# A change to a kernel

A Trainium2 kernel in Tile. Each change is traced through the code before it is run; then its result is given, and at the end why.

## The inputs

From the reference program:

~~~python
D_MODEL = 1024
BATCH = 1
SEQ = 128
DEPTH = 2
DEC_BATCH = 1
DEC_SEQ = 256
PAST_LEN = 128
GRID_W = 64
DN_HEADS = D_MODEL // 128
DN_DK = 128
DN_DV = 128
DN_CHUNK = 64
CONV_K = 3
SC_WIDTH = D_MODEL
ATT_HEADS = D_MODEL // 128
ATT_KV_HEADS = ATT_HEADS // 4
HEAD_DIM = 128
Q_BLOCK = 128
ROPE_THETA = 10000.0
MLP_HIDDEN = 4 * D_MODEL
N_BRANCH = 3
RMS_EPS = 1e-6
IN_SIZES = (DN_HEADS * DN_DK, DN_HEADS * DN_DK, DN_HEADS * DN_DV, DN_HEADS * DN_DV, 2 * DN_HEADS, 2 * DN_HEADS, SC_WIDTH, SC_WIDTH, SC_WIDTH, ATT_HEADS * HEAD_DIM, ATT_KV_HEADS * HEAD_DIM, ATT_KV_HEADS * HEAD_DIM, N_BRANCH * D_MODEL)
IN_TOTAL = sum(IN_SIZES)
kernel_name = "hybrid_flow_prefix_trunk_step"
~~~

The reference program's inputs, by name, type and shape:

~~~text
x_prompt: float32 [1, 128, 1024]
x_sample: float32 [1, 256, 1024]
cache_k: float32 [1, 2, 128, 2, 128]
cache_v: float32 [1, 2, 128, 2, 128]
state_dn: float32 [1, 2, 2, 8, 128, 128]
c: float32 [1, 1024]
c_ctx: float32 [1024]
w_mod: float32 [2, 1024, 6144]
b_mod: float32 [2, 6144]
g_pre_mix: float32 [2, 1024]
g_post_mix: float32 [2, 1024]
g_pre_mlp: float32 [2, 1024]
g_post_mlp: float32 [2, 1024]
w_in: float32 [2, 1024, 11808]
w_conv_dn: float32 [2, 3, 3072]
a_log: float32 [2, 2, 8]
dt_bias: float32 [2, 2, 8]
g_dn_out: float32 [2, 128]
w_conv_sc: float32 [2, 3, 1024]
g_q: float32 [2, 128]
g_k: float32 [2, 128]
w_br_dn: float32 [2, 1024, 1024]
w_br_sc: float32 [2, 1024, 1024]
w_br_att: float32 [2, 1024, 1024]
w_out: float32 [2, 1024, 1024]
w_mlp_up: float32 [2, 1024, 4096]
w_mlp_down: float32 [2, 4096, 1024]
~~~

## The kernel

This version passes the check below. Parts that the changes do not touch are left out, as marked.

~~~python
from contextlib import ExitStack
import numpy as np
import concourse.bass as bass
import concourse.tile as tile
from concourse import mybir
F32 = mybir.dt.float32
F32R = mybir.dt.float32r
AF = mybir.ActivationFunctionType
ALU = mybir.AluOpType
AX = mybir.AxisListType
ADD, SUB, MUL = ALU.add, ALU.subtract, ALU.mult
P = 128
L = 2
H = 8
T = 384
EPS = 1e-6
STREAMS = ((0, 128), (128, 384))
CW = 1024
W_DK, W_DQ, W_DV, W_SB, W_SCG, W_SX, W_MG = 0, 8, 16, 24, 32, 40, 48
W_BRDN, W_BRSC, W_BRATT, W_OUT, W_UP, W_DOWN = 72, 80, 88, 96, 104, 136
NW = 168
KPARTS = ((0, 1, 2), (3, 4, 5), (6, 7))
HALVES = ((0, 1, 2, 3), (4, 5, 6, 7))
RATE_A = 4
SHARE = 3
RATE_B = 2
# ... lines 27 to 29 left out
PSUM_TAGS = ("mm", "ax")
DRAM_TAGS = ("scr", "xd")
class Recorder:
    def __init__(self):
        self.ops, self.cls, self.hold = [], "bg", None
        self.tag, self.cap = {}, {}
        self.acc, self.masks, self.uses, self.first, self.lastpe = {}, {}, {}, {}, {}
    def region(self, ap):
        if self.tag[ap.tensor.name] in DRAM_TAGS:
            return 0, 1, 1
# ... lines 40 to 50 left out
        return self.masks[key]
    def record(self, eng, real, method, a, k):
        op = Op()
        op.i, op.eng, op.call, op.a, op.k, op.cls = len(self.ops), eng, getattr(real, method), a, k, self.cls
        outs, ins = [], []
# ... lines 56 to 62 left out
        op.deps, op.need, op.tiles = {}, [], set()
        op.cost = cost(op, method, outs, ins, self.tag)
        op.outs = [v.tensor.name for v in outs]
        op.ins = [v.tensor.name for v in ins]
        for v, w in [(v, 0) for v in ins] + [(v, 1) for v in outs]:
            name = v.tensor.name
            if name.startswith("in_") or name.startswith("out_"):
                continue
            if name not in self.acc:
                assert w, (name, method)
                self.acc[name], self.uses[name] = [], 0
                op.need.append(name)
                self.first[name] = op
            elif self.first[name] is not op:
                op.deps.setdefault(self.first[name], False)
            if name not in op.tiles:
                op.tiles.add(name)
                self.uses[name] += 1
            p0, p1, m = self.region(v)
            ps = self.tag[name] in PSUM_TAGS
            keep = []
            for o, q0, q1, mm, ww in self.acc[name]:
                hit = (w or ww) and o is not op and (
                    (p0 < q1 and q0 < p1 and m & mm) or (ps and o.eng != eng))
                if hit:
                    op.deps[o] = True
                if not (hit and w and p0 <= q0 and q1 <= p1 and not (mm & ~m)):
                    keep.append((o, q0, q1, mm, ww))
            if ps and w and eng == "PE":
                if name in self.lastpe and self.lastpe[name] is not op:
                    op.deps.setdefault(self.lastpe[name], False)
                self.lastpe[name] = op
            keep.append((op, p0, p1, m, w))
            self.acc[name] = keep
        if eng == "SP" and self.cls == "bg" and self.hold:
            op.deps.setdefault(self.hold, False)
        self.ops.append(op)
        return op
class Pool:
    def __init__(self, rec, tc, es, name, bufs=1, **k):
        self.rec, self.bufs = rec, bufs
        self.pool = es.enter_context(tc.tile_pool(name=name, bufs=bufs, **k))
    def tile(self, shape, dt, tag=None, name=None, bufs=None):
        tag, bufs = tag or name, bufs or self.bufs
        t = self.pool.tile(shape, dt, tag=tag, name=name, bufs=bufs)
        self.rec.tag[t.tensor.name] = tag
        assert self.rec.cap.setdefault(tag, bufs) == bufs, tag
        return t
class Eng:
    def __init__(self, rec, name, real):
        self.rec, self.name, self.real = rec, name, real
    def __getattr__(self, method):
        return lambda *a, **k: self.rec.record(self.name, self.real, method, a, k)
def isap(v):
    return type(v).__name__ == "AP"
def size(ap):
    n = 1
    for _, c in ap.ap[1:]:
        n *= c
    return n
def cost(op, method, outs, ins, tag):
    n = max(size(v) for v in outs[:1] + ins)
    ps = any(tag.get(v.tensor.name) in PSUM_TAGS for v in outs + ins)
    if op.eng == "PE":
        n = size(outs[0])
        if "tile_position" in op.k:
            return 40.0 + n / 2.4
        if method == "transpose":
            return n * 2 / 2.4 + 3
        if ins[0].dtype == F32R and n >= 256:
            return n / 2.4 + 3
        return max(312.0 if n < 32 else 164.0, n * 4 / 2.4 + 3)
    if op.eng == "ACT":
        c = 51 + n * 0.833 + (0 if ps else 42)
        c += 93 * sum(isap(op.k.get(x)) for x in ("bias", "scale")) + 93 * (method == "mul")
        return c + (93 if "accum_out" in op.k else 0)
    if op.eng == "DVE":
        if method == "reciprocal":
            return 69 + 6.25 * n
        fast = method in ("tensor_scalar", "tensor_copy") and not ps
        sc = sum(isap(op.k.get(x)) for x in ("scalar", "scalar1", "scalar2"))
        return 69 + n * 1.042 * (0.5 if fast else 1) + 58 * sc
    if op.eng == "POOL":
        if method == "memset":
            return 35 + n * 0.833
        if method == "affine_select":
            return 160 + n * 0.83
        if method == "tensor_copy":
            return 120 + n * 3.34
        return (150 + n * 2.1) if op.k.get("op") != ALU.pow else 300 + 165 * n
    return max(56.0, n * outs[0].shape[0] * 4 / 360.0)
LAT = {("PE", "ACT"): 197, ("PE", "DVE"): 196, ("PE", "POOL"): 220, ("PE", "SP"): 200,
# ... lines 155 to 157 left out
def latency(a, b, true):
    if a == "SP":
        return 908.0
    if a == b:
        return 127.0 if a == "DVE" and true else 0.0
    return float(LAT[a, b])
def schedule(rec, par):
# ... lines 165 to 167 left out
    for o in ops:
        o.left = len(o.deps) + len(o.need)
        o.ready = 0.0
        o.prio = o.i - par["off"].get((o.eng, o.cls), 0)
        for d in o.deps:
            users[d.i].append(o)
# ... lines 174 to 189 left out
    def enable(o):
        heapq.heappush(future[o.eng], (o.ready, o.prio, o.i))
    def grant(tg):
        q, f = queue[tg], free[tg]
        while q and f:
            t = heapq.heappop(f)
            o, _ = q.pop()
            o.ready = max(o.ready, t)
            o.left -= 1
            if o.left == 0:
                enable(o)
# ... lines 201 to 205 left out
    done = 0
# ... lines 207 to 276 left out
NAMES = {}
PAR = {"off": {**{(e, "crit"): 4000 for e in ("PE", "ACT", "DVE", "POOL")}, ("PE", "gemm"): -1500, ("ACT", "w"): 300, ("DVE", "w"): 300, ("SP", "w"): 300}, "margin": 300.0, "gmargin": 0.0}
def run_schedule(rec):
    order = schedule(rec, PAR)
    print("PREDICTED", max(o.end for o in order) / 1e3, "ops", len(order))
    return order
def build(tc, aps):
    nc = tc.nc
    rec = Recorder()
    PE, ACT, DVE, POOL, SP = (Eng(rec, n, r) for n, r in (
        ("PE", nc.tensor), ("ACT", nc.scalar), ("DVE", nc.vector), ("POOL", nc.gpsimd), ("SP", nc.sync)))
# ... lines 288 to 299 left out
    def trt(name="tr"):
        return tr.tile([P, T], F32, tag="tr", name=name)
    def mmtile():
        return pmm.tile([P, 512], F32, tag="mm", name="mm")
    def axtile():
        return pax.tile([P, 512], F32, tag="ax", name="ax")
    ident = const.tile([P, P], F32, name="ident")
    ones = const.tile([P, P], F32, name="ones")
    utri = const.tile([P, P], F32, name="utri")
    ltri = const.tile([P, P], F32, name="ltri")
    sel = const.tile([P, 3, 3], F32, name="sel")
    delta = const.tile([P, 2, 3, 32], F32, name="delta")
    rc = const.tile([P, 2, P], F32, name="rc")
    rs = const.tile([P, 2, P], F32, name="rs")
    mhalf = const.tile([P, 48], F32, name="mhalf")
    xe = const.tile([P, 2, 3, P], F32, name="xe")
    csil = const.tile([P, 8, 32], F32, name="csil")
    bmod = const.tile([P, L, 6, 8], F32, name="bmod")
    gn = const.tile([P, L, 4, 8], F32, name="gn")
    mod = const.tile([P, L, 6, 2, 8], F32, name="mod")
    gpre = const.tile([P, L, 2, 2, 8], F32, name="gpre")
    gpost = const.tile([P, L, 2, 2, 8], F32, name="gpost")
    cdn = const.tile([P, L, 24, 3], F32, name="cdn")
    csc = const.tile([P, L, 8, 3], F32, name="csc")
    gdn = const.tile([P, L], F32, name="gdn")
    gqc = const.tile([P, L], F32, name="gqc")
    alog = const.tile([P, L, 16], F32, name="alog")
    dtb = const.tile([P, L, 16], F32, name="dtb")
    h_hi = [hp.tile([P, T], F32R, tag=f"hh{k}", name=f"hh{k}") for k in range(8)]
    h_lo = [hp.tile([P, T], F32R, tag=f"hl{k}", name=f"hl{k}") for k in range(8)]
    xt = [hp.tile([P, T], F32, tag=f"xt{k}", name=f"xt{k}") for k in range(8)]
    ot = [hp.tile([P, T], F32, tag=f"ot{k}", name=f"ot{k}") for k in range(8)]
    a_hi = [hp.tile([P, T], F32R, tag=f"ah{k}", name=f"ah{k}") for k in range(8)]
    a_lo = [hp.tile([P, T], F32R, tag=f"al{k}", name=f"al{k}") for k in range(8)]
    aacts = list(zip(a_hi, a_lo))
    S = {}
    fetched = {}
    def fetch(key):
        rec.cls = "w"
        fetch_(key)
        rec.cls = "bg"
    def fetch_(key):
# ... lines 342 to 353 left out
        raw = wp.tile([P, CW], F32, tag="wr", name="wr", bufs=4)
# ... lines 355 to 358 left out
        hi = wp.tile([P, CW], F32R, tag="wh", name="wh")
        lo = wp.tile([P, CW], F32R, tag="wl", name="wl")
        ACT.copy(hi[:, :n], raw[:, :n])
        DVE.tensor_tensor(out=lo[:, :n], in0=raw[:, :n], in1=hi[:, :n].bitcast(F32), op=SUB)
        fetched[key] = (hi, lo)
    def rsqrt(src, n, tag):
        y = sm.tile([P, n], F32, tag=tag + "y", name=tag + "y", bufs=2)
        t = sm.tile([P, n], F32, tag=tag + "t", name=tag + "t", bufs=2)
        POOL.tensor_tensor(out=y, in0=src, in1=mhalf[:, :n], op=ALU.pow)
        DVE.tensor_tensor(out=t, in0=y, in1=y, op=MUL)
        DVE.tensor_tensor(out=t, in0=t, in1=src, op=MUL)
        DVE.tensor_scalar(out=t, in0=t, scalar1=-0.5, scalar2=1.5, op0=MUL, op1=ADD)
        DVE.tensor_tensor(out=y, in0=y, in1=t, op=MUL)
        return y
    def rsqrt_pool(mean):
        m, y, t = (sm.tile([P, 3], F32, tag="np_" + n, name="np_" + n, bufs=2) for n in "myt")
        POOL.tensor_scalar(out=m, in0=mean, scalar1=0.0, scalar2=EPS, op0=ALU.max, op1=ADD)
        POOL.tensor_tensor(out=y, in0=m, in1=mhalf[:, :3], op=ALU.pow)
        POOL.tensor_tensor(out=t, in0=y, in1=y, op=MUL)
        POOL.tensor_tensor(out=t, in0=t, in1=m, op=MUL)
        POOL.tensor_scalar(out=t, in0=t, scalar1=-0.5, scalar2=1.5, op0=MUL, op1=ADD)
        POOL.tensor_tensor(out=y, in0=y, in1=t, op=MUL)
        return y
    def tok_means(ps, col, *srcs):
        n = 3 * len(srcs)
        for j, src in enumerate(srcs):
            for t in range(3):
                PE.matmul(ps[:, col:col + 3], lhsT=src[:, t * P:(t + 1) * P], rhs=sel[:, t, :],
                          start=3 * j + t == 0, stop=3 * j + t == n - 1)
    def bcast(y):
        rb = axtile()
        for t in range(3):
            PE.matmul(rb[:, t * P:(t + 1) * P], lhsT=y[:, t:t + 1].to_broadcast([P, P]), rhs=ident,
                      start=True, stop=True)
        return rb
    def split(k, src):
        ACT.copy(a_hi[k], src)
        POOL.tensor_tensor(out=a_lo[k], in0=src, in1=a_hi[k].bitcast(F32), op=SUB)
    def fm_mm(ps, w, acts, first=True, last=True):
        hi, lo = w
        rec.cls = "gemm"
        for k, (ah, al) in enumerate(acts):
            wh, wl = hi[:, k * P:(k + 1) * P], lo[:, k * P:(k + 1) * P]
            PE.matmul(ps[:, :T], lhsT=wh, rhs=ah, start=first and k == 0, stop=False)
            PE.matmul(ps[:, :T], lhsT=wh, rhs=al, start=False, stop=False)
            PE.matmul(ps[:, :T], lhsT=wl, rhs=ah, start=False, stop=last and k == 7)
        rec.cls = "bg"
# ... lines 406 to 408 left out
    done = set()
    def X(fn, *a):
        items.append(((), lambda _: fn(*a)))
    def advance(th, n):
        for _ in range(n):
            try:
                next(th[0])
            except StopIteration:
                threads.remove(th)
                done.add(th[2])
                return False
        return True
    def PRE(keys):
        items.append((("pre",) + tuple(keys), None))
    def START(name, rate, gen, *a):
        items.append(((), lambda _: threads.append([gen(*a), rate, name])))
    def JOIN(*names):
        def run(_):
            for name in names:
                while name not in done:
                    for th in list(threads):
                        advance(th, 1)
        items.append(((), run))
    def G(keys, fn):
        items.append((tuple(keys), fn))
    def FM(l, row, acts, evac):
        def run(ch):
            ps = mmtile()
            fm_mm(ps, ch[0], acts)
            evac(ps)
        G([("w", l, row)], run)
    def TM(kind, l, g, n, evac):
        st = {}
# ... lines 442 to 463 left out
    def setup():
# ... lines 465 to 471 left out
        th = const.tile([P, 8, 2], F32, name="cth")
        cr = const.tile([P, 8, 2], F32, name="craw")
        DVE.tensor_copy(cr, csil[:, :, 0:2])
        ACT.activation(out=th, in_=cr, func=AF.Tanh, scale=0.5)
        DVE.scalar_tensor_tensor(out=th, in0=th, scalar=1.0, in1=cr, op0=ADD, op1=MUL)
        DVE.tensor_scalar(out=csil[:, :, 0:2], in0=th, scalar1=0.5, scalar2=None, op0=MUL)
    def hold():
        rec.hold = S["mm"]
    def late_consts():
        for t_, n_ in ((utri, "utri"), (ltri, "ltri"), (delta, "delta"), (rc, "rc"), (rs, "rs"), (cdn, "cdn"),
                       (csc, "csc"), (gdn, "gdn"), (gqc, "gqc")):
            SP.dma_start(t_, aps[n_])
        for t_, n_ in ((alog, "alog"), (dtb, "dtb")):
            SP.dma_start(t_, aps[n_].partition_broadcast(P))
    def modpiece(l, *pieces):
        st, m = {}, len(pieces)
        n = 256 * m
        def run_k(k):
            def run(ch):
                if k == 0:
                    st["ps"] = axtile()
                for j in range(4):
                    q, c0 = divmod(j * n, 1024)
                    S["mm"] = PE.matmul(st["ps"][32 * j:32 * j + 32, :n], lhsT=csil[:, k, :],
                                        rhs=ch[q][:, c0:c0 + n], start=k == 0, stop=k == 7, tile_position=(0, 32 * j))
                if k == 7:
                    finish()
            return run
# ... lines 500 to 521 left out
    def small(name):
        return sm.tile([P, 3], F32, tag=name, name=name, bufs=2)
    def add_to(acc, f, eng, src):
        if f:
            eng.tensor_tensor(out=acc, in0=acc, in1=src, op=ADD)
    def make_h(l, i, rb, k):
        t = trt("ht")
        DVE.tensor_tensor(out=t, in0=rb[:, :T], in1=xt[k], op=MUL)
        for c, (a, b) in enumerate(STREAMS):
            g, sh = gpre[:, l, i, c, k:k + 1], mod[:, l, 3 * i, c, k:k + 1]
            if k % 2:
                ACT.activation(out=t[:, a:b], in_=t[:, a:b], func=AF.Identity, scale=g, bias=sh)
            else:
                DVE.tensor_scalar(out=t[:, a:b], in0=t[:, a:b], scalar1=g, scalar2=sh, op0=MUL, op1=ADD)
        ACT.copy(h_hi[k], t)
        (DVE if k % 2 else POOL).tensor_tensor(out=h_lo[k], in0=t, in1=h_hi[k].bitcast(F32), op=SUB)
    def first_norm():
        acc = kqp.tile([P, T], F32, tag="QT", name="acco")
        for k in range(8):
            sq = acc if k == 0 else trt("sq")
            ACT.activation(out=sq, in_=xt[k], func=AF.Square)
            add_to(acc, k, POOL if k % 2 else DVE, sq)
        ps = axtile()
        tok_means(ps, 0, acc)
        sx = S["sx"] = small("n_sx")
        ACT.copy(sx, ps[:, 0:3])
        S["rb"] = bcast(rsqrt_pool(sx))
    def post_evac(l, i, f, src, last):
        if f == 0:
            S["acc"] = [kqp.tile([P, T], F32, tag=tg, name="acc") for tg in ("QT", "KT", "Kt")]
# ... lines 552 to 573 left out
    def residual(last):
# ... lines 575 to 591 left out
        rec.cls = "bg"
    def add_out(k, eng):
        DVE.tensor_tensor(out=ot[k], in0=S["rr"][:, :T], in1=ot[k], op=MUL)
        eng.tensor_tensor(out=xt[k], in0=xt[k], in1=ot[k], op=ADD)
    def layer(l):
        st = {}
        def pre0():
            for k in range(8):
                SP.dma_start(xt[k], aps["x"][:, k, :])
            first_norm()
        def pre_h():
# ... lines 603 to 606 left out
            else:
                residual(False)
                xd = S["xdram"] = dram.tile([P, 8, T], F32, name="xd")
# ... lines 610 to 614 left out
        def open_mixer():
            st["kq"], st["at"], st["dn"] = kqp, atp, dnp
            at = atp
            st["KTp"] = at.tile([P, 2, P], F32, name="KTp")
            st["KTs"] = at.tile([P, 2, T], F32, name="KTs")
            st["V"] = at.tile([P, 4, 2, P], F32, name="V")
            st["cq"] = at.tile([P, 2, P], F32, name="cq")
            st["sq"] = at.tile([P, 2, P], F32, name="sq")
            SP.dma_start(st["KTs"][:, :, 0:P], aps["ckT"][l])
            SP.dma_start(st["V"][:, 3], aps["cv"][l])
            gkb = st["gkb"] = at.tile([P, P], F32, name="gkb")
# ... lines 626 to 631 left out
            st["bt"] = sm.tile([P, 2, 8, 3], F32, tag="bt", name="bt")
            st["z"] = sm.tile([P, 2, 8, 3], F32, tag="z", name="z")
        def rope(dst, t1, u):
            d, a, b = (v.rearrange("p n (x h m) -> p n x h m", x=2, h=2) for v in (dst, t1, u))
            for hf in range(2):
                for n in range(dst.shape[1]):
                    DVE.tensor_tensor(out=d[:, n, :, hf], in0=a[:, n, :, hf], in1=b[:, n, :, 1 - hf], op=ADD)
        def evac_k(t, ps):
            at = st["at"]
            ss = at.tile([P, 2], F32, tag="kss", name="kss", bufs=2)
# ... lines 642 to 673 left out
        def evac_v(t, ps):
            ACT.copy(st["V"][:, t], ps[:, :256].rearrange("p (n d) -> p n d", n=2))
            DVE.tensor_tensor(out=st["z"][:, :, :, t], in0=ps[:, 256:272].rearrange("p (d h) -> p d h", d=2),
                              in1=dtb[:, l, :].rearrange("p (d h) -> p d h", d=2), op=ADD)
            if t == 0:
                SP.dma_start(aps["nv"][l], st["V"][:, 0])
        def gates():
            C = lambda n: sm.tile([P, 48], F32, tag=n, name=n)
# ... lines 682 to 697 left out
            ea = sm.tile([P, 16], F32, name="gea")
            ACT.activation(out=ea, in_=alog[:, l, :], func=AF.Exp)
            g = sm.tile([P, 16, 3], F32, name="gg")
# ... lines 701 to 719 left out
            scr = dram.tile([48, P], F32, name="scr")
            SP.dma_start(scr, row[:48, :P])
            st["scr"] = scr
        def conv(src, w, dst, c0):
            ACT.mul(dst, src, w[:, 1:2])
            for a, b in STREAMS:
                DVE.scalar_tensor_tensor(out=dst[:, a + 1:b], in0=src[:, a:b - 1], scalar=w[:, 0:1],
                                         in1=dst[:, a + 1:b], op0=MUL, op1=ADD)
                DVE.scalar_tensor_tensor(out=dst[:, a:b - 1], in0=src[:, a + 1:b], scalar=w[:, 2:3],
                                         in1=dst[:, a:b - 1], op0=MUL, op1=ADD)
        def evac_qkv(h, which):
            def run(ps):
# ... lines 732 to 736 left out
                if which < 2:
                    d = kq.tile([P, T], F32, tag="QT" if which == 0 else "KT", name="QK")
                else:
                    d = trt("vt")
                DVE.scalar_tensor_tensor(out=d, in0=th, scalar=1.0, in1=c, op0=ADD, op1=MUL)
                pt = axtile()
                for t in range(3):
                    PE.transpose(pt[:, t * P:(t + 1) * P], d[:, t * P:(t + 1) * P], ident)
                if which < 2:
                    ss = kq.tile([P, 3], F32, tag="ssq" if which == 0 else "ssk", name="ss")
# ... lines 747 to 752 left out
                if which > 0:
                    tok = kq.tile([P, 3, P], F32, tag="Kt" if which == 1 else "Vt", name="tok")
                    ACT.copy(tok.rearrange("p t d -> p (t d)"), pt[:, :T])
                    st[("", "Kt", "Vt")[which], h] = tok
            return run
        def evac_dg(g):
            def run(t, ps):
                kq = st["kq"]
                if t == 0:
                    st["sg", g] = kq.tile([P, 3, 256], F32, tag="sg", name="sg", bufs=1)
                th = trt("gth")
                ACT.activation(out=th[:, :256], in_=ps[:, :256], func=AF.Tanh, scale=0.5)
                DVE.scalar_tensor_tensor(out=st["sg", g][:, t, :], in0=th[:, :256], scalar=1.0, in1=ps[:, :256],
                                         op0=ADD, op1=MUL)
            return run
        sel3 = lambda v, h: v.rearrange("p (d h t) -> p d h t", d=2, h=8)[:, :, h, :]
        def rows(h):
            return st["scr"].rearrange("(d h t) f -> d h t f", d=2, h=8)[:, h]
        def delta_a(h):
            while ("KT", h) not in st or ("Vt", h) not in st:
                yield
            dn = st["dn"]
            W = lambda n, s, b=1: dn.tile([P] + s, F32, tag=n, name=n, bufs=b)
            KT, QT, ssk = st["KT", h], st["QT", h], st["ssk", h]
            gc, egc, bt = sel3(st["gc"], h), sel3(st["egc"], h), st["bt"][:, :, h, :]
            E = W("E", [2, 3, P], 2)
            SP.dma_start(E.rearrange("p d t f -> p d (t f)"), rows(h).rearrange("d t f -> d (t f)").partition_broadcast(P))
            kk = W("kk", [3], 2)
            DVE.tensor_scalar(out=kk, in0=ssk, scalar1=4 * EPS, scalar2=None, op0=ADD)
            rk = rsqrt(kk, 3, "rk_")
            rk2 = W("rk2", [3], 2)
            DVE.reciprocal(out=rk2, in_=kk)
            cM, cS, cV = W("cM", [2, 3], 2), W("cS", [2, 3], 2), W("cV", [2, 3], 2)
            bc = lambda v: v.unsqueeze(1).to_broadcast([P, 2, 3])
            DVE.scalar_tensor_tensor(out=cM, in0=bt, scalar=-0.5, in1=bc(rk2), op0=MUL, op1=MUL)
            DVE.scalar_tensor_tensor(out=cV, in0=bt, scalar=0.25, in1=bc(rk), op0=MUL, op1=MUL)
            DVE.tensor_tensor(out=cS, in0=cM, in1=egc, op=MUL)
            yield
            for d in range(2):
                for t in range(3):
                    ACT.activation(out=E[:, d, t, :], in_=E[:, d, t, :], func=AF.Abs, bias=gc[:, d, t:t + 1],
                                   scale=-1.0)
            ACT.activation(out=E, in_=E, func=AF.Exp, scale=-1.0)
            yield
            while h and ("nt", l, h - 1) not in done:
                yield
            pg, pq = axtile(), axtile()
            for t in range(3):
                s = slice(t * P, (t + 1) * P)
                PE.matmul(pg[:, s], lhsT=KT[:, s], rhs=KT[:, s], start=True, stop=True)
            for t in range(3):
                s = slice(t * P, (t + 1) * P)
                PE.matmul(pq[:, s], lhsT=KT[:, s], rhs=QT[:, s], start=True, stop=True)
            M = W("M", [2, 3, P])
            for d in range(2):
                for t in range(3):
                    DVE.scalar_tensor_tensor(out=M[:, d, t, :], in0=pg[:, t * P:(t + 1) * P],
                                             scalar=cM[:, d, t:t + 1], in1=E[:, d, t, :], op0=MUL, op1=MUL)
                yield
            for d in range(2):
                DVE.tensor_tensor(out=E[:, d].rearrange("p t f -> p (t f)"), in0=pq[:, :T],
                                  in1=E[:, d].rearrange("p t f -> p (t f)"), op=MUL)
            yield
            Mc, Pr = (W(n, [2, 3, 32]) for n in ("Mc", "Pr"))
            Xc = W("Xc", [2, 3, 32], 2)
            Mr = W("Mr", [3, 32])
            for q in range(4):
                s = slice(32 * q, 32 * q + 32)
                POOL.tensor_copy(Mr[s, :, ::-1], M[s, 1, :, s])
            for q in range(4):
                s = slice(32 * q, 32 * q + 32)
                POOL.tensor_copy(Mc[s, 0], M[s, 0, :, s])
            DVE.stream_shuffle(out=Mc[:, 1], in_=Mr, mask=list(range(31, -1, -1)))
            POOL.tensor_copy(Pr, delta)
            DVE.tensor_copy(Xc[:, :, :, 0], delta[:, :, :, 0])
            yield
            for q in range(4):
                s = slice(32 * q, 32 * q + 32)
                POOL.memset(M[s, 0, :, 32 * q:], 0.0)
                POOL.memset(M[s, 1, :, :32 * q + 32], 0.0)
            for d in range(2):
                sg = 1 if d == 0 else -1
                POOL.affine_select(out=E[:, d], in_=E[:, d], compare_op=ALU.is_ge, fill=0.0, base=0,
                                   pattern=[[0, 3], [sg, P]], channel_multiplier=-sg)
            yield
            f6 = lambda v: v.rearrange("p d t c -> p (d t) c")
            for i in range(1, 32):
                MB = W("MB", [2, 3, 32], 2)
                DVE.stream_shuffle(out=f6(MB)[:, :, 0:i], in_=f6(Mc)[:, :, 0:i], mask=[i] * 32)
                DVE.tensor_tensor(out=f6(Pr)[:, :, 0:i], in0=f6(MB)[:, :, 0:i], in1=f6(Xc)[:, :, 0:i], op=MUL)
                DVE.tensor_reduce(out=f6(Xc)[:, :, i], in_=f6(Pr)[:, :, 0:i + 1], axis=AX.X, op=ADD)
                yield
            st["dn", h] = (E, cS, cV, M, Xc)
        def delta_b(h):
            dn = st["dn"]
            W = lambda n, s, b=1: dn.tile([P] + s, F32, tag=n, name=n, bufs=b)
            E, cS, cV, M, Xc = st["dn", h]
            KT, QT, Kt, Vt, ssq = (st[n, h] for n in ("KT", "QT", "Kt", "Vt", "ssq"))
            edl, egl = sel3(st["edl"], h), sel3(st["egl"], h)
            for q in range(4):
                s = slice(32 * q, 32 * q + 32)
                POOL.tensor_copy(xe[s, 0, :, s], Xc[s, 0])
                POOL.tensor_copy(xe[s, 1, :, s], Xc[s, 1, :, ::-1])
            S0 = W("S0", [2, P])
            SP.dma_start(S0, aps["st"][l, h])
            Qe = W("Qe", [2, 2, P])
            SP.dma_start(Qe.rearrange("p d t f -> p d (t f)"),
                         rows(h)[:, 1:3, :].rearrange("d t f -> d (t f)").partition_broadcast(P))
            R, Rp, Y = W("R", [2, 3, P]), W("Rp", [2, 3, P]), W("Y", [2, 3, P])
            for d in range(2):
                for t in range(3):
                    ACT.mul(R[:, d, t, :], Vt[:, t, :], cV[:, d, t:t + 1])
            yield
            NT = W("NT", [2, 3, P])
            for d in range(2):
                pn = axtile()
                for t in range(3):
                    PE.matmul(pn[:, t * P:(t + 1) * P], lhsT=M[:, d, t, :], rhs=xe[:, d, t, :], start=True, stop=True)
                ACT.copy(NT[:, d].rearrange("p t f -> p (t f)"), pn[:, :T])
            done.add(("nt", l, h))
            ACT.activation(out=Qe, in_=Qe, func=AF.Exp)
            for d in range(2):
                POOL.tensor_tensor(out=Qe[:, d], in0=Qe[:, d], in1=QT[:, P:T].rearrange("p (t f) -> p t f", t=2),
                                   op=MUL)
            yield
            def solve(probs):
                pr = axtile()
                for j, (d, t) in enumerate(probs):
                    PE.matmul(pr[:, j * P:(j + 1) * P], lhsT=xe[:, d, t, :], rhs=R[:, d, t, :], start=True, stop=True)
                for j, (d, t) in enumerate(probs):
                    ACT.copy(Rp[:, d, t, :], pr[:, j * P:(j + 1) * P])
                yield
                src = Rp
                for it in range(3):
                    pz = axtile()
                    for j, (d, t) in enumerate(probs):
                        PE.matmul(pz[:, j * P:(j + 1) * P], lhsT=NT[:, d, t, :], rhs=src[:, d, t, :],
                                  start=True, stop=True)
                    for j, (d, t) in enumerate(probs):
                        DVE.tensor_tensor(out=Y[:, d, t, :], in0=pz[:, j * P:(j + 1) * P], in1=Rp[:, d, t, :], op=ADD)
                    src = Y
                    yield
            def kstate(probs, Sx):
                pk = axtile()
                for j, (d, t) in enumerate(probs):
                    PE.matmul(pk[:, j * P:(j + 1) * P], lhsT=KT[:, t * P:(t + 1) * P], rhs=Sx[:, d, :],
                              start=True, stop=True)
                for j, (d, t) in enumerate(probs):
                    DVE.scalar_tensor_tensor(out=R[:, d, t, :], in0=pk[:, j * P:(j + 1) * P],
                                             scalar=cS[:, d, t:t + 1], in1=R[:, d, t, :], op0=MUL, op1=ADD)
            first, second = ((0, 1), (1, 2)), ((0, 2), (1, 1))
            prompt = ((0, 0), (1, 0))
            kstate(first, S0)
            yield
            yield from solve(first + prompt)
            vd = W("vd", [4, P])
            for j, (d, t) in enumerate(first + prompt):
                ACT.mul(vd[:, j, :], Y[:, d, t, :], edl[:, d, t:t + 1])
            pS = axtile()
            for j, (d, t) in enumerate(first + prompt):
                PE.matmul(pS[:, j * P:(j + 1) * P], lhsT=Kt[:, t, :], rhs=vd[:, j, :], start=True, stop=True)
            S1 = W("S1", [2, P])
            for j, (d, t) in enumerate(first):
                DVE.scalar_tensor_tensor(out=S1[:, d, :], in0=S0[:, d, :], scalar=egl[:, d, t:t + 1],
                                         in1=pS[:, j * P:(j + 1) * P], op0=MUL, op1=ADD)
            so = W("so", [2, P])
            ACT.copy(so.rearrange("p d f -> p (d f)"), pS[:, 2 * P:4 * P])
            SP.dma_start(aps["ns"][l, h], so)
            yield
            kstate(second, S1)
            yield
            yield from solve(second)
            while ("sg", h // 2) not in st:
                yield
            po = axtile()
            for t in range(3):
                s = po[:, t * P:(t + 1) * P]
                for d in range(2):
                    PE.matmul(s, lhsT=E[:, d, t, :], rhs=Y[:, d, t, :], start=d == 0, stop=t == 0 and d == 1)
                if t:
                    for d in range(2):
                        Sx = S0 if (d, t) in first else S1
                        PE.matmul(s, lhsT=Qe[:, d, t - 1, :], rhs=Sx[:, d, :], start=False, stop=d == 1)
            ro = W("ro", [3], 2)
            for t in range(3):
                junk = trt("junk")
                ACT.activation(out=junk[:, :P], in_=po[:, t * P:(t + 1) * P], func=AF.Square,
                               accum_out=ro[:, t:t + 1])
            yield
            eq = W("eq", [3], 2)
            DVE.tensor_scalar(out=eq, in0=ssq, scalar1=EPS * P, scalar2=4 * EPS * EPS * P, op0=MUL, op1=ADD)
# ... lines 944 to 947 left out
            for t in range(3):
                s = slice(t * P, (t + 1) * P)
                DVE.scalar_tensor_tensor(out=od[:, s], in0=po[:, s], scalar=r[:, t:t + 1],
                                         in1=sg[:, t, (h % 2) * P:(h % 2 + 1) * P], op0=MUL, op1=MUL)
            yield
            pt = axtile()
            for t in range(3):
                PE.transpose(pt[:, t * P:(t + 1) * P], od[:, t * P:(t + 1) * P], ident)
            DVE.tensor_scalar(out=ot[h], in0=pt[:, :T], scalar1=gdn[:, l:l + 1], scalar2=0.5, op0=MUL, op1=MUL)
        def evac_q(g):
            def run(t, ps):
                at = st["at"]
                if t == 0:
                    st["qss", g] = at.tile([P, 3, 2], F32, tag="qss", name="qss", bufs=2)
# ... lines 962 to 969 left out
                if t == 0:
                    ACT.copy(qv, pv)
                else:
                    u = trt("qu")
# ... lines 974 to 976 left out
                    rope(qv, qv, uv)
                ps2 = axtile()
                for hh in range(2):
                    PE.transpose(ps2[:, hh * P:(hh + 1) * P], qv[:, hh, :], ident)
                for hh in range(2):
                    ACT.copy(ot[2 * g + hh][:, t * P:(t + 1) * P], ps2[:, hh * P:(hh + 1) * P])
            return run
        def attn_scale(g):
            at = st["at"]
            ss = st["qss", g].rearrange("p t n -> p (t n)")
            ms = at.tile([P, 6], F32, tag="qms", name="qms", bufs=2)
            DVE.tensor_scalar(out=ms, in0=ss, scalar1=1.0 / P, scalar2=EPS, op0=MUL, op1=ADD)
            r = rsqrt(ms, 6, "q_")
            sc = at.tile([P, 3, 2], F32, tag="qsc", name="qsc", bufs=2)
            DVE.tensor_scalar(out=sc.rearrange("p t n -> p (t n)"), in0=r, scalar1=P ** -0.5, scalar2=None, op0=MUL)
            st["qsc", g] = sc
        def attn():
            for h in range(8):
                while ("qsc", h // 2) not in st:
                    yield
                yield from attn_head(h)
        def attn_head(h):
# ... lines 999 to 1001 left out
            PT = at.tile([P, 3, 256], F32, tag="PT", name="PT")
            PT0 = trt("pt0")
            mx = at.tile([P, 3], F32, tag="mx", name="mx", bufs=2)
            smx = at.tile([P, 3], F32, tag="smx", name="smx", bufs=2)
            for t in range(3):
# ... lines 1007 to 1013 left out
                p = at.tile([P, T], F32, tag="p", name="p", bufs=2)
# ... lines 1015 to 1034 left out
        def evac_sc(f, which):
            def run(ps):
                kq = st["kq"]
                if which == 0:
                    c = st["scx"] = kq.tile([P, T], F32, tag="scx", name="scx", bufs=1)
                    ACT.copy(c, ps[:, :T])
                elif which == 1:
                    p = trt("scp")
                    DVE.tensor_tensor(out=p, in0=ps[:, :T], in1=st["scx"], op=MUL)
                    c = st["scc"] = kq.tile([P, T], F32, tag="scc", name="scc", bufs=1)
# ... lines 1045 to 1050 left out
        def evac_mg(f, keep=False):
            def run(ps):
                kq = st["kq"]
                th = st["gth", f] = xt[f] if keep else kq.tile([P, T], F32, tag="mg", name="mgth", bufs=2)
                ACT.activation(out=th, in_=ps[:, :T], func=AF.Tanh, scale=0.5)
            return run
        def evac_y(f, first):
            def run(ps):
                th, mix = st["gth", f], xt[f]
                if first:
                    DVE.scalar_tensor_tensor(out=mix, in0=th, scalar=1.0, in1=ps[:, :T], op0=ADD, op1=MUL)
                else:
                    DVE.scalar_tensor_tensor(out=th, in0=th, scalar=1.0, in1=ps[:, :T], op0=ADD, op1=MUL)
                    POOL.tensor_tensor(out=mix, in0=mix, in1=th, op=ADD)
            return run
        def split_mix(f):
            DVE.tensor_scalar(out=xt[f], in0=xt[f], scalar1=0.5, scalar2=None, op0=MUL)
            split(f, xt[f])
# ... lines 1069 to 1085 left out
        def qkv(h):
            FM(l, W_DK + h, hacts, evac_qkv(h, 1))
            FM(l, W_DQ + h, hacts, evac_qkv(h, 0))
            FM(l, W_DV + h, hacts, evac_qkv(h, 2))
        def merge(f, wrow, br, first):
            if not first:
                FM(l, W_MG + 8 * br + f, hacts, evac_mg(f))
            FM(l, wrow + f, aacts, evac_y(f, first))
        def scf(f):
            FM(l, W_SCG + f, hacts, evac_sc(f, 0))
            FM(l, W_SX + f, hacts, evac_sc(f, 1))
            FM(l, W_SB + f, hacts, evac_sc(f, 2))
        def qgroup(g):
            TM("q", l, g, 256, evac_q(g))
            X(attn_scale, g)
# ... lines 1101 to 1133 left out
        def more(n):
            for _ in range(min(n, len(m2))):
                items.append(m2.pop(0))
# ... lines 1137 to 1141 left out
        def reload_x():
            for k in range(8):
                SP.dma_start(xt[k], S["xdram"][:, k, :])
# ... lines 1145 to 1148 left out
        def open_mlp():
            u = [(atp if tg == "PT" else dnp).tile([P, 2, T], F32R, tag=tg, name=f"u{k}", bufs=2 if tg == "E" else 1)
                 for k, tg in enumerate(("E", "E", "M", "R", "Rp", "Y", "NT", "PT"))]
            st["u"] = list(aacts) + [(t[:, 0], t[:, 1]) for t in u]
        def mid():
            residual(False)
            for k in range(8):
                add_out(k, DVE if k < 2 or k % 2 == 0 else POOL)
                make_h(l, 1, S["rb"], k)
# ... lines 1158 to 1166 left out
        def evac_up(k):
            def run(ps):
                r, u = trt("relu"), trt("u2")
                ACT.activation(out=r, in_=ps[:, :T], func=AF.Relu)
                DVE.tensor_tensor(out=u, in0=ps[:, :T], in1=r, op=MUL)
                hi, lo = st["u"][k]
                ACT.copy(hi, u)
                POOL.tensor_tensor(out=lo, in0=u, in1=hi.bitcast(F32), op=SUB)
            return run
# ... lines 1176 to 1179 left out
                def go(ch):
                    if j == 0:
                        box["ps"] = mmtile()
                    ps = box["ps"]
                    fm_mm(ps, ch[0], st["u"][8 * j:8 * j + 8], j == 0, j == 1)
                    if j == 1:
                        if hf == 0:
                            ACT.copy(ot[m], ps[:, :T])
                        else:
                            DVE.tensor_tensor(out=ot[m], in0=ps[:, :T], in1=ot[m], op=ADD)
                            post_evac(l, 1, m, ot[m], l + 1 == L)
# ... lines 1191 to 1199 left out
        def end():
            if l + 1 == L:
                residual(True)
                for k in range(8):
                    add_out(k, POOL if k % 2 else DVE)
                    SP.dma_start(aps["y"][:, k, :], xt[k])
# ... lines 1206 to 1213 left out
    early = set()
# ... lines 1215 to 1250 left out
    row, col = (tok // 64).astype(np.float32), (tok % 64).astype(np.float32)
# ... lines 1252 to 1285 left out
    def fm(m):
        return m.reshape(L, 8, P, -1, P).transpose(0, 3, 2, 1, 4).reshape(L, -1, P, 1024)
    def tm(m, n, parts):
        return m.reshape(L, parts, 8 // parts, P, -1, n).transpose(0, 4, 1, 3, 2, 5).reshape(L, -1, parts, P, 8 // parts * n)
    dn = a["w_mlp_down"].reshape(L, 4, 8, P, 8, P).transpose(0, 4, 1, 3, 2, 5).reshape(L, 32, P, 1024)
# ... lines 1291 to 1296 left out
OUTS = {"y": (P, 8, T), "nk": (L, P, 2, P), "nv": (L, P, 2, P), "ns": (L, 8, P, 2, P)}
def kernel(**inputs):
# ... lines 1299 to 1302 left out
    aps = {k[3:]: nc.dram_tensor(k, v.shape, mybir.dt.from_np(v.dtype), kind="ExternalInput").ap()
           for k, v in arrays.items()}
    for k, s in OUTS.items():
        aps[k] = nc.dram_tensor(f"out_{k}", s, F32, kind="ExternalOutput").ap()
# ... lines 1307 to 1314 left out
~~~

## The check

Each version is built for the chip and then run in the instruction-level simulator with its race detector on. The run must end, and the outputs must be finite and agree with the reference within bounds. A version can fail by a data race, a semaphore race, a deadlock, NaN or inf, wrong values, a read of memory that it has not written, or a refusal by the build. The simulator fills memory that was never written with NaN and refuses most reads of bytes that still belong to an earlier tile. Tile gives a tile its slot at its first write; tiles of one tag take their slots in the order in which the code first writes them, while other ready work may be reordered; a deadlock over slots is found when the kernel is built.

## Change 1, to the kernel above

~~~diff
--- before.py
+++ after.py
@@ -127,6 +127,8 @@
         n = size(outs[0])
         if "tile_position" in op.k:
             return 40.0 + n / 2.4
+        if method == "matmul" and ins[0].ap[0][1] < P:
+            return 45.0 if n <= 32 else 95.0
         if method == "transpose":
             return n * 2 / 2.4 + 3
         if ins[0].dtype == F32R and n >= 256:
@@ -794,8 +796,6 @@
                                    scale=-1.0)
             ACT.activation(out=E, in_=E, func=AF.Exp, scale=-1.0)
             yield
-            while h and ("nt", l, h - 1) not in done:
-                yield
             pg, pq = axtile(), axtile()
             for t in range(3):
                 s = slice(t * P, (t + 1) * P)
@@ -826,10 +826,6 @@
             POOL.tensor_copy(Pr, delta)
             DVE.tensor_copy(Xc[:, :, :, 0], delta[:, :, :, 0])
             yield
-            for q in range(4):
-                s = slice(32 * q, 32 * q + 32)
-                POOL.memset(M[s, 0, :, 32 * q:], 0.0)
-                POOL.memset(M[s, 1, :, :32 * q + 32], 0.0)
             for d in range(2):
                 sg = 1 if d == 0 else -1
                 POOL.affine_select(out=E[:, d], in_=E[:, d], compare_op=ALU.is_ge, fill=0.0, base=0,
@@ -842,34 +838,77 @@
                 DVE.tensor_tensor(out=f6(Pr)[:, :, 0:i], in0=f6(MB)[:, :, 0:i], in1=f6(Xc)[:, :, 0:i], op=MUL)
                 DVE.tensor_reduce(out=f6(Xc)[:, :, i], in_=f6(Pr)[:, :, 0:i + 1], axis=AX.X, op=ADD)
                 yield
-            st["dn", h] = (E, cS, cV, M, Xc)
+            nt = W("NT", [2, 3, P]).rearrange("p d t f -> p (d t f)")
+            U1, U2, Xn, Xh = (nt[:, a:b].rearrange("p (t f) -> p t f", t=n)
+                              for a, b, n in ((0, 96, 3), (96, 288, 3), (288, 480, 6), (480, 672, 3)))
+            DVE.transpose(Xn[:, 0:3], Xc[:, 0])
+            DVE.transpose(Xn[:, 3:6], Xc[:, 1, :, ::-1])
+            Q = [slice(32 * q, 32 * q + 32) for q in range(4)]
+            POOL.memset(Xh[Q[0], :, 32:64], 0.0)
+            POOL.memset(Xh[Q[3], :, 0:32], 0.0)
+            for q in range(4):
+                d = q // 2
+                POOL.tensor_copy(Xh[Q[q], :, Q[q % 2]], Xn[Q[q], 3 * d:3 * d + 3])
+            while h and ("solved", l, h - 1) not in done:
+                yield
+            for d in range(2):
+                for q in range(4):
+                    POOL.tensor_copy(xe[Q[q], d, :, Q[q]], Xc[Q[q], d, :, ::-1] if d else Xc[Q[q], d])
+            yield
+            p1 = axtile()
+            p1a = p1[:, 0:96].rearrange("p (t f) -> p t f", t=3)
+            p1b = p1[:, 96:192].rearrange("p (t f) -> p t f", t=3)
+            p1c = p1[:, 192:288].rearrange("p (t f) -> p t f", t=3)
+            for t in range(3):
+                for a in range(4):
+                    b, d = a ^ 1, a % 2
+                    PE.matmul(p1a[Q[a], t], lhsT=M[Q[b], d, t, Q[a]], rhs=xe[Q[b], d, t, Q[b]], start=True, stop=True)
+            ACT.copy(U1, p1a)
+            yield
+            for t in range(3):
+                for a in range(4):
+                    PE.matmul(p1b[Q[a], t], lhsT=Xn[Q[a], 3 * (a % 2) + t], rhs=U1[Q[a], t], start=True, stop=True)
+                for a in (0, 3):
+                    PE.matmul(p1c[Q[a ^ 1], t], lhsT=U1[Q[a], t], rhs=Xn[Q[a], 3 * (a % 2) + t], start=True, stop=True)
+            for a in range(4):
+                eng = ACT.copy if a % 2 else DVE.tensor_copy
+                eng(xe[Q[a], a % 2, :, Q[a ^ 1]], p1b[Q[a]])
+            ACT.copy(Xh[Q[1], :, Q[0]], p1c[Q[1]])
+            DVE.tensor_copy(Xh[Q[2], :, Q[1]], p1c[Q[2]])
+            yield
+            HF = (slice(0, 64), slice(64, 128))
+            p2 = axtile()
+            p2a = p2[:, 0:192].rearrange("p (t f) -> p t f", t=3)
+            p2b = p2[:, 192:384].rearrange("p (t f) -> p t f", t=3)
+            for t in range(3):
+                for d in range(2):
+                    a, b = HF[d], HF[1 - d]
+                    PE.matmul(p2a[a, t], lhsT=M[b, d, t, a], rhs=xe[b, d, t, b], start=True, stop=True)
+            ACT.copy(U2, p2a)
+            yield
+            for t in range(3):
+                for d in range(2):
+                    PE.matmul(p2b[HF[d], t], lhsT=Xh[HF[d], t], rhs=U2[HF[d], t], start=True, stop=True)
+            ACT.copy(xe[HF[0], 0, :, HF[1]], p2b[HF[0]])
+            DVE.tensor_copy(xe[HF[1], 1, :, HF[0]], p2b[HF[1]])
+            yield
+            st["dn", h] = (E, cS, cV)
         def delta_b(h):
             dn = st["dn"]
             W = lambda n, s, b=1: dn.tile([P] + s, F32, tag=n, name=n, bufs=b)
-            E, cS, cV, M, Xc = st["dn", h]
+            E, cS, cV = st["dn", h]
             KT, QT, Kt, Vt, ssq = (st[n, h] for n in ("KT", "QT", "Kt", "Vt", "ssq"))
             edl, egl = sel3(st["edl"], h), sel3(st["egl"], h)
-            for q in range(4):
-                s = slice(32 * q, 32 * q + 32)
-                POOL.tensor_copy(xe[s, 0, :, s], Xc[s, 0])
-                POOL.tensor_copy(xe[s, 1, :, s], Xc[s, 1, :, ::-1])
             S0 = W("S0", [2, P])
             SP.dma_start(S0, aps["st"][l, h])
             Qe = W("Qe", [2, 2, P])
             SP.dma_start(Qe.rearrange("p d t f -> p d (t f)"),
                          rows(h)[:, 1:3, :].rearrange("d t f -> d (t f)").partition_broadcast(P))
-            R, Rp, Y = W("R", [2, 3, P]), W("Rp", [2, 3, P]), W("Y", [2, 3, P])
+            R, Y = W("R", [2, 3, P]), W("Y", [2, 3, P])
             for d in range(2):
                 for t in range(3):
                     ACT.mul(R[:, d, t, :], Vt[:, t, :], cV[:, d, t:t + 1])
             yield
-            NT = W("NT", [2, 3, P])
-            for d in range(2):
-                pn = axtile()
-                for t in range(3):
-                    PE.matmul(pn[:, t * P:(t + 1) * P], lhsT=M[:, d, t, :], rhs=xe[:, d, t, :], start=True, stop=True)
-                ACT.copy(NT[:, d].rearrange("p t f -> p (t f)"), pn[:, :T])
-            done.add(("nt", l, h))
             ACT.activation(out=Qe, in_=Qe, func=AF.Exp)
             for d in range(2):
                 POOL.tensor_tensor(out=Qe[:, d], in0=Qe[:, d], in1=QT[:, P:T].rearrange("p (t f) -> p t f", t=2),
@@ -879,19 +918,8 @@
                 pr = axtile()
                 for j, (d, t) in enumerate(probs):
                     PE.matmul(pr[:, j * P:(j + 1) * P], lhsT=xe[:, d, t, :], rhs=R[:, d, t, :], start=True, stop=True)
-                for j, (d, t) in enumerate(probs):
-                    ACT.copy(Rp[:, d, t, :], pr[:, j * P:(j + 1) * P])
-                yield
-                src = Rp
-                for it in range(3):
-                    pz = axtile()
-                    for j, (d, t) in enumerate(probs):
-                        PE.matmul(pz[:, j * P:(j + 1) * P], lhsT=NT[:, d, t, :], rhs=src[:, d, t, :],
-                                  start=True, stop=True)
-                    for j, (d, t) in enumerate(probs):
-                        DVE.tensor_tensor(out=Y[:, d, t, :], in0=pz[:, j * P:(j + 1) * P], in1=Rp[:, d, t, :], op=ADD)
-                    src = Y
-                    yield
+                return pr
+            pos = ((0, 1, 2), (0, 2, 1))
             def kstate(probs, Sx):
                 pk = axtile()
                 for j, (d, t) in enumerate(probs):
@@ -901,34 +929,41 @@
                     DVE.scalar_tensor_tensor(out=R[:, d, t, :], in0=pk[:, j * P:(j + 1) * P],
                                              scalar=cS[:, d, t:t + 1], in1=R[:, d, t, :], op0=MUL, op1=ADD)
             first, second = ((0, 1), (1, 2)), ((0, 2), (1, 1))
-            prompt = ((0, 0), (1, 0))
+            early = ((0, 0), (0, 1), (1, 0), (1, 2))
             kstate(first, S0)
             yield
-            yield from solve(first + prompt)
+            pr = solve(early)
             vd = W("vd", [4, P])
-            for j, (d, t) in enumerate(first + prompt):
-                ACT.mul(vd[:, j, :], Y[:, d, t, :], edl[:, d, t:t + 1])
+            for j, (d, t) in enumerate(early):
+                DVE.tensor_scalar(out=vd[:, j, :], in0=pr[:, j * P:(j + 1) * P], scalar1=edl[:, d, t:t + 1],
+                                  scalar2=None, op0=MUL)
+            for d in range(2):
+                ACT.copy(Y[:, d, 0:2, :].rearrange("p t f -> p (t f)"), pr[:, 2 * d * P:(2 * d + 2) * P])
+            yield
             pS = axtile()
-            for j, (d, t) in enumerate(first + prompt):
+            for j, (d, t) in enumerate(early):
                 PE.matmul(pS[:, j * P:(j + 1) * P], lhsT=Kt[:, t, :], rhs=vd[:, j, :], start=True, stop=True)
             S1 = W("S1", [2, P])
-            for j, (d, t) in enumerate(first):
+            for d, t in first:
                 DVE.scalar_tensor_tensor(out=S1[:, d, :], in0=S0[:, d, :], scalar=egl[:, d, t:t + 1],
-                                         in1=pS[:, j * P:(j + 1) * P], op0=MUL, op1=ADD)
+                                         in1=pS[:, (2 * d + 1) * P:(2 * d + 2) * P], op0=MUL, op1=ADD)
             so = W("so", [2, P])
-            ACT.copy(so.rearrange("p d f -> p (d f)"), pS[:, 2 * P:4 * P])
+            ACT.copy(so, pS.rearrange("p (d t f) -> p d t f", d=2, t=2)[:, :, 0, :])
             SP.dma_start(aps["ns"][l, h], so)
             yield
             kstate(second, S1)
             yield
-            yield from solve(second)
+            pr = solve(second)
+            ACT.copy(Y[:, :, 2, :], pr[:, 0:2 * P].rearrange("p (d f) -> p d f", d=2))
+            done.add(("solved", l, h))
+            yield
             while ("sg", h // 2) not in st:
                 yield
             po = axtile()
             for t in range(3):
                 s = po[:, t * P:(t + 1) * P]
                 for d in range(2):
-                    PE.matmul(s, lhsT=E[:, d, t, :], rhs=Y[:, d, t, :], start=d == 0, stop=t == 0 and d == 1)
+                    PE.matmul(s, lhsT=E[:, d, t, :], rhs=Y[:, d, pos[d][t], :], start=d == 0, stop=t == 0 and d == 1)
                 if t:
                     for d in range(2):
                         Sx = S0 if (d, t) in first else S1
~~~

### Trace

1. Hunks in order.
- `cost`: a new estimate for matmuls with fewer than 128 contraction rows. It touches only the recorder's schedule.
- `delta_a`: the `("nt", l, h - 1)` spin before `pg, pq` is removed.
- `delta_a`: the POOL memsets of `M` are removed.
- `delta_a` tail: the new tile `nt` (tag NT, 768 fp32, bufs 1) is cut into `U1` 0:96, `U2` 96:288, `Xn` 288:480, `Xh` 480:672. It adds DVE transposes, a "solved" spin, the `xe` diagonal copies, PSUM tiles `p1` and `p2` (tag ax) with 32-row and 64-row matmuls, and off-diagonal copies into `xe`. `delta_b` loses its `xe` copies, `Rp` and `NT`.
- `solve`: one matmul per problem, and `pr` is returned.
- `delta_b` tail: the order `early`, `vd` on DVE, `Y` slots by `pos`, new `pS` slices, `done.add(("solved", l, h))`.

2. `cost`. `ins[0].ap[0][1]` is the partition count of an input. It returns a float, and 32-row calls get 45 while 64-row calls get 95. Only the order of issue moves.

3. The removed "nt" spin. It kept head h's `M` (bufs 1) from being written before head h-1's readers were recorded. All readers of `M` are now in `delta_a` itself (`Mr`, `Mc`, `p1a`, `p2a`). The START lines for `delta_a` and `delta_b` are left out, so their interleave is not guessed. Within a head, the writes of `M` come before its reads.

4. `xe` is one const tile rewritten per head. `while h and ("solved", l, h - 1) not in done` stands before the first `POOL.tensor_copy(xe[...])`. The flag is set after `solve(second)`, the last reader of `xe`. The write-after-read edge is therefore recorded in the right order. The blocks of `xe` that no copy writes (the lower ones for d=0, the upper ones for d=1) depend on `setup`, which is partly left out.

5. `nt` coverage. The ranges end at 672 of 768 and do not overlap.
- `Xn`: both halves are written by `DVE.transpose`, 32 by 32 blocks, from `Xc`. Columns 0 to 31 of `Xc` are all written by the loop.
- `Xh`: q=0 writes columns 0:32 of Q0 and the memset writes 32:64. q=1 writes 32:64 of Q1 and `p1c[Q[1]]` fills 0:32. q=2 writes 0:32 of Q2 and `p1c[Q[2]]` fills 32:64. q=3 writes 32:64 of Q3 and the memset writes 0:32. All of `Xh` is written before `p2b` reads it.
- `U1` comes from `p1a`, with a=0..3 and t=0..2 covering all 128 partitions by 96 columns. `U2` comes from `p2a`, with both halves written.

6. Removed memsets of `M`. The new reads are `M[Q[b], d, t, Q[a]]` with (a,b,d) = (0,1,0), (1,0,1), (2,3,0), (3,2,1), then `M[64:128, 0, t, 0:64]` and `M[0:64, 1, t, 64:128]`. For d=0 these lie strictly below the diagonal blocks and for d=1 strictly above. These are the regions that the memsets left intact, so the values read are unchanged.

7. Tile positions of the new matmuls. The Trainium skill, "TensorE: Matmul & The Clock Gate", states that the row tile is the start partition of `lhsT` and `rhs`, and the column tile is the start partition of the output. It also states that matmuls on distinct row groups run concurrently.
- `p1a`, t=0: a=0 has rows 32, output partitions 0:32. a=1 has rows 0, output 32:64. a=2 has rows 96, output 64:96. a=3 has rows 64, output 96:128. All write columns 0:32.
- t=1 and t=2 repeat this at columns 32:64 and 64:96.
- `p1` is `[P, 512]` fp32, 2 KiB per partition, one bank. Four row tiles thus write one bank back to back.

8. Is anything ordering them beyond the queue? `record` adds `op.deps.setdefault(self.lastpe[name], False)`, which fixes only the issue order. Tile gives two TensorE instructions queue order only, and that does not cover writes from different row tiles into one bank. Each row tile needs its own PSUM tile, and here one tile serves all four. In `p1a` alone each quadrant is written by one row tile (Q0 always by row 32, Q1 always by row 0), so the measured same-quadrant case does not arise there. The vendor's bank-wide rule is still broken.

9. `p1b` and `p1c`, same bank.
- `p1b[Q[a], t]` has row 32a and output quadrant a.
- `p1c[Q[a ^ 1], t]` with a=0 has row 0 and output Q1, columns 192:224 at t=0. With a=3 it has row 96 and output Q2.
- Issue order at t=0: (row 0, Q0), (row 32, Q1), (row 64, Q2), (row 96, Q3), (row 0, Q1), (row 96, Q2). At t=1 it continues with (row 0, Q0), (row 32, Q1), (row 64, Q2).
- Quadrant Q1 of the bank is written by rows 32 and 0, and Q2 by rows 64 and 96, a few instructions apart. All depend only on `ACT.copy(U1, p1a)` and on `Xn`, so one wait stands before the first and none between them.
- The Trainium skill, "PSUM — Partial Sum Buffer", states that different row tiles cannot access one bank at once and that software has to synchronise them. It records two such writes into one bank and quadrant raising the collision error at 4 or more columns. These matmuls have 32 columns.
- This is an unordered pair of PSUM writes, on every head and every schedule.

10. `p2`. `p2a[0:64]` comes from rows 64 and `p2a[64:128]` from rows 0, again one bank with two row tiles and no wait between. `p2b` swaps the pairing, but it waits on `ACT.copy(U2, p2a)`. ACT and DVE reads of `p1b`, `p1c` and `p2b` share a bank, and Tile serialises two different engines on one tile.

11. Legality. `lhsT` and `rhs` start at the same partition in every new matmul, at 0, 32, 64 or 96, and outputs start on quadrant edges. The POOL operands `Xh`, `Xn`, `xe` and `Xc` are in SBUF. The DVE `tensor_scalar` has one PSUM input with a pointer scalar. No `tile_position` is passed. The Trainium skill does not say how the builder treats an implicit position at partition 96, so no refusal is concluded.

12. `delta_b` indices. `early` puts (0,0), (0,1), (1,0), (1,2) at j=0..3. `Y[:, 1, 0:2]` gets (1,0) and (1,2), matching `pos[1] = (0, 2, 1)`. Slot 2 gets (0,2) and (1,1). `S1` reads j=1 and j=3, which is `first`. `so` reads j=0 and j=2, the prompt pair. `pr` and `pS` fill 512 columns, exactly one bank. `NT` keeps its size and tag `Rp` survives in `open_mlp`, with no new tag, so SBUF does not grow.

13. Weighing. Coverage and indices hold in steps 5, 6 and 12. The fault shown by printed lines is that TensorE writes from different row tiles go into the single bank of `p1` with queue order only, first across quadrants in `p1a` and then within Q1 and Q2 in `p1b` and `p1c`. It occurs at layer 0, head 0, on every schedule. A build refusal over tile positions or a slot deadlock is possible but rests on unseen behaviour. The forecast is a PSUM bank conflict reported as a data race.

Verdict before the run: it fails with a data race (chance of passing: 12 in 100).

### Result

The version failed with a data race.

~~~text
PsumBankConflict: PSUM bank conflict (core 0): PE WRITE(ax_563) and the earlier PE WRITE(ax_563) both use PSUM bank 4, partitions 32-63, and nothing orders them: the earlier instruction is PE instruction #832 and engine PE is only synchronized with PE instructions through #823. PSUM collision: two Tensor Engine matmuls from different row tiles (stationary operands at SBUF partitions 32 and 0, tiling mode 32x32) write the same PSUM bank quadrant (partitions 32-63 and 32-63) without ordering. The PE array runs different row tiles of one tiling mode concurrently; on trn2 this is NRT error 1004 (PSUM_COLLISION) at 4 or more fp32 columns per matmul and silently wrong sums at 1-2 columns.
Prior Instruction I-5796 :  PE Matmult out=[dt.float32@ax_563_set+16480:[[512, 32], [1, 32]]] in=[dt.float32@NT_562_set+24576:[[768, 32], [1, 32]], dt.float32@NT_562_set+24960:[[768, 32], [1, 32]]] start_tensor_calc=True stop_tensor_calc=True tile_size=(32, 32) tile_position=(32, 32) 
Current Instruction I-5799 :  PE Matmult out=[dt.float32@ax_563_set+16576:[[512, 32], [1, 32]]] in=[dt.float32@NT_562_set+288:[[768, 32], [1, 32]], dt.float32@NT_562_set:[[768, 32], [1, 32]]] start_tensor_calc=True stop_tensor_calc=True tile_size=(32, 32) tile_position=(0, 32) 
~~~

## Trying a fix

Step 9 found this pair: I-5796 is the `p1b` matmul with `a=1`, row tile 32; I-5799 is `p1c` with `a=0`, row tile 0; both write partitions 32-63 of `ax_563`. A repair must put a wait between the groups; evacuating `p1b` first needs no extra `ax` slot.

~~~diff
--- before.py
+++ after.py
@@ -869,9 +869,10 @@
                 for a in range(4):
                     PE.matmul(p1b[Q[a], t], lhsT=Xn[Q[a], 3 * (a % 2) + t], rhs=U1[Q[a], t], start=True, stop=True)
-                for a in (0, 3):
-                    PE.matmul(p1c[Q[a ^ 1], t], lhsT=U1[Q[a], t], rhs=Xn[Q[a], 3 * (a % 2) + t], start=True, stop=True)
             for a in range(4):
                 eng = ACT.copy if a % 2 else DVE.tensor_copy
                 eng(xe[Q[a], a % 2, :, Q[a ^ 1]], p1b[Q[a]])
+            for t in range(3):
+                for a in (0, 3):
+                    PE.matmul(p1c[Q[a ^ 1], t], lhsT=U1[Q[a], t], rhs=Xn[Q[a], 3 * (a % 2) + t], start=True, stop=True)
             ACT.copy(Xh[Q[1], :, Q[0]], p1c[Q[1]])
             DVE.tensor_copy(Xh[Q[2], :, Q[1]], p1c[Q[2]])
~~~

The four copies wait for the `p1b` writes, and `p1c` waits for the copies because both engines touch one PSUM tile. Within `p1c`, partitions 32-63 take only row tile 0 and 64-95 only row tile 96. `p2a` and `p2b` are parted by the `U2` copy. Tile counts and allocation order stay. The new schedule, later heads and the unseen `setup` zeroing of `xe` remain the risks, judged small since the block algebra holds. Chance of passing: 84 in 100.

The patched version passed the check.

The run confirms that the race is gone and that no second fault hid behind it in the check; the patched version was not run on a chip. The patch cures the fault: `p1c` now waits for the copies out of `p1`, and so for the `p1b` writes. It gives up issuing the `p1b` and `p1c` matmuls with no wait between them; nothing else of the change is lost. The copies did not overlap `p1c` before either, since they came after it in the code and read the same PSUM tile. The try says that a repair must put a wait between the groups, which is too strong: a PSUM tile of its own for `p1c` would also keep the two row tiles out of one bank, since two live tiles never share a bank.

## Why change 1 failed

The rule comes from the message and from the Trainium skill, "PSUM — Partial Sum Buffer": two row tiles of one tiling mode must not write one bank and quadrant without order, and queue order is none. Before the change, the replaced matmuls used all 128 rows, one row tile, so queue order was enough. At 32 columns a chip would report error 1004. The vendor sentence there forbids sharing bank-wide, as `p1a` and `p2a` still do; that case was not run on a chip.

The trace in hindsight. The forecast was right, and step 9 decided it: the row tiles that it lists for Q1, 32 and 0, are the reported pair.

Step 13 is false as to the check in "first across quadrants in `p1a`". The first report is `p1b` against `p1c`, and the patched version keeps `p1a` unchanged. The two row tiles of `p2a` in step 10 also stand in the patched version and are accepted, since the halves use different quadrants.

Step 8 is too strict for the check in "Each row tile needs its own PSUM tile": the patched version still writes `p1` from four row tiles and passes, because no quadrant takes two of them without a wait between.

Step 5 is false in one detail: the loop writes columns 1 to 31 of `Xc`, and column 0 is written before it by `DVE.tensor_copy(Xc[:, :, :, 0], delta[:, :, :, 0])`. Its conclusion that `Xn` is covered still holds.

The runs settle the doubt about implicit tile positions in step 11 and the one about a slot deadlock in step 13: the kernel built and ran. Steps 3 and 4 rested on left-out START and `setup` lines, and the patched version bears them out in the simulator.

To carry over. When a change packs 32-row or 64-row matmuls into one PSUM tile, list for each matmul its row tile (the start partition of `lhsT`) and its output quadrant. Flag any quadrant of one bank written by two row tiles of one tiling mode with neither a TensorE wait that covers the earlier write nor an explicit drain between them.
